# A change to a kernel

A Trainium2 kernel in raw Bass. Each change is traced through the code before it is run; then its result is given, and at the end why.

## The inputs

From the reference program:

~~~python
D_MODEL = 1024
BATCH = 1
SEQ = 512
DEPTH = 1
GRID_W = 64
CTX_LEN = 256
RET_HEADS = 4
RET_DK = 128
RET_DV = 128
RET_CHUNK = 128
WIN_HEADS = 8
WIN_KV_HEADS = 2
WIN_HEAD_DIM = 64
WINDOW = 128
WIN_BLOCK = 128
NA_HEADS = 8
NA_HEAD_DIM = 64
NA_ROWS_MAX = 8
NA_COLS = 16
N_EXPERTS = 16
EXPERT_HIDDEN = 1024
CAPACITY_FACTOR = 2
N_BRANCHES = 3
N_MOD = 6
ROPE_BASE = 10000.0
EPS = 1e-6
NEG_INF = -1e30
RET_QK = RET_HEADS * RET_DK
RET_V = RET_HEADS * RET_DV
WIN_Q = WIN_HEADS * WIN_HEAD_DIM
WIN_KV = WIN_KV_HEADS * WIN_HEAD_DIM
NA_W = NA_HEADS * NA_HEAD_DIM
IN_SPLITS = (('q_r', RET_QK), ('k_r', RET_QK), ('v_r', RET_V), ('g_r', RET_V),
             ('q_w', WIN_Q), ('k_w', WIN_KV), ('v_w', WIN_KV),
             ('q_n', NA_W), ('k_n', NA_W), ('v_n', NA_W),
             ('gates', N_BRANCHES * D_MODEL))
IN_COLS = 2 * RET_QK + 2 * RET_V + WIN_Q + 2 * WIN_KV + 3 * NA_W + N_BRANCHES * D_MODEL
KV_NAMES = ('k_r', 'v_r', 'k_w', 'v_w', 'k_n', 'v_n')
def setup_inputs(seed=0):
    out = dict(first_inputs(seed))
    for name, value in second_inputs(seed + 1).items():
        if name != "x":
            out[name + "_2"] = value
    return out
def setup_inputs(seed=0):
    import zlib
    import numpy as np
    out = dict(_drawn_inputs(seed))
    spreads = {}
    factors = {'b_mod': 2.985,
     'g_mix': 7.649,
     'g_ffn': 7.759,
     'ret_gn': 8.0,
     'win_sink': 8.0,
     'na_rpb': 8.0,
     'mla_q_norm_2': 8.0,
     'mla_kv_norm_2': 6.026,
     'gla_af_b_2': 5.416,
     'gla_ab_b_2': 5.725,
     'pool_scale_2': 4.481,
     'gla_af_w2_2': 3.973,
     'gla_ab_w2_2': 3.941,
     'gla_norm_2': 4.794}
    for name, (base, spread) in spreads.items():
        noise = np.random.default_rng([zlib.crc32(name.encode()), seed]).standard_normal(out[name].shape)
        drawn = base * np.exp(spread * noise) if base else spread * noise
        out[name] = jnp.asarray(drawn.astype(out[name].dtype))
    for name, factor in factors.items():
        out[name] = (out[name] * factor).astype(out[name].dtype)
    return out
~~~

## The kernel

This version passes the check below. Parts that the changes do not touch are left out, as marked.

~~~python
import concourse.bass as bass
from concourse import mybir
from contextlib import ExitStack
import numpy as np
P = 128
D = 1024
KT = D // P
CTX, SEQ = 256, 512
TOK = CTX + SEQ
TT = TOK // P
EPS = 1e-6
NE, CAP, FF = 16, 64, 1024
# ... lines 13 to 18 left out
ALL = ((0, 384), (384, 384))
# ... lines 20 to 23 left out
B2 = dict(q=0, kv=256, kr=384, mgate=416, px=928, pgate=1440, gq=1952, gk=2208, gv=2464, af=2976,
          ab=2992, ggate=3008, merge=3520)
LAYERS = (0, 1)
# ... lines 27 to 31 left out
def stream_plan():
    def cols(w, lead, name, c0, n):
        return [((name, t), w, lead, None, np.arange(c0 + t * P, c0 + t * P + P)) for t in range(n)]
    def rhs(w, lead, name, c0, n, per=2):
# ... lines 36 to 49 stand in the diff
            for g in (f, f + 1):
                c0 = B1["gates"] + b * D + g * P
# ... lines 52 to 65 stand in the diff
        small[0:16] = B2["af"] + np.arange(16)
        small[32:48] = B2["ab"] + np.arange(16)
# ... lines 68 to 74 stand in the diff
        ukv = np.arange(8)[:, None] * 128 + np.arange(64)[None, :]
# ... lines 76 to 89 left out
def is_split(name):
# ... lines 91 to 96 stand in the diff
PARAMS = (("bmod", 96), ("gmix", 16), ("gffn", 8), ("gfinal", 8), ("cond", 16), ("cond2", 16),
          ("retgn", 4), ("sink", 8), ("decay", 8)) + tuple(
# ... lines 99 to 131 left out
    flip = np.zeros((P, P), f)
# ... lines 133 to 142 left out
    row, col = (t // 64).astype(f), (t % 64).astype(f)
# ... lines 144 to 172 left out
def program(nc, dram, scratch, out):
# ... lines 174 to 177 left out
    plan = [p[0] for p in stream_plan()]
    rounds = padded_tiles(len(plan)) // (NSLOT * 2)
    with ExitStack() as ctx:
        def sbuf(name, cols):
            return ctx.enter_context(nc.sbuf_tensor(name, [P, cols], f32))
        with nc.sbuf_tensor("residual", [P, KT * TOK], f32) as R, nc.sbuf_tensor("hidden", [P, KT * TOK], f32) as H:
            R3, H3 = (a[:, :].rearrange("p (k t) -> p k t", k=KT) for a in (R, H))
# ... lines 185 to 187 left out
        parts = ctx.enter_context(nc.sbuf_tensor("weight_parts", [P, 4096], f32r))[:, :]
# ... lines 189 to 194 stand in the diff
            pass
        arena_parts = ctx.enter_context(nc.sbuf_tensor("arena_parts", [P, ARENA], f32r))
        small = sbuf("small", 520)
# ... lines 198 to 205 left out
        psum_full = sem("psum_full")
        group_no = {}
        def cols(*name):
            g = group_no[name]
            return psum[:, (g % 3) * 1024:(g % 3) * 1024 + 1024]
        def C(name, n=None):
            a, b = CCOL[name]
            return con[:, a:b]
        def Pm(name):
            a, b = PCOL[name]
            return par[:, a:b]
        def area(at, n):
            assert at + n <= ARENA, (at, n, ARENA)
            return arena[:, at:at + n]
        def split(ap, **kw):
            (k, v), = kw.items()
            return ap.rearrange(f"p ({k} n) -> p {k} n", **kw)
# ... lines 223 to 232 left out
        modA = split(small[:, 0:96], a=48)
        gmA = split(small[:, 96:112], a=KT)
# ... lines 235 to 241 stand in the diff
        sums = small[:, 248:264]
        esink = small[:, 264:280]
# ... lines 244 to 265 left out
            def next(self, name, n=1):
                self.seen[name] = self.seen.get(name, 0) + n
                return sem(name), self.at(self.seen[name], name)
# ... lines 269 to 271 left out
            def sig(self, name, n=1):
                self.made[name] = self.made.get(name, 0) + n
                self.last = (sem(name), self.made[name], name)
                return sem(name), n
            def read(self, *name):
                g = group_no[name]
                self.last = (psum_free[g % 3], g // 3 + 1, "slot")
                return psum_free[g % 3], 1
            def own(self):
                s, v, key = self.last
                return s, self.at(v, key)
            def written(self, *name):
                return psum_full, self.at(group_no[name] + 1, "groups")
            def taken(self, *name):
                g = group_no[name]
                return psum_free[g % 3], self.at(g // 3 + 1, "slot")
# ... lines 288 to 300 left out
        RET = 6144
# ... lines 302 to 313 left out
        WIN = 6144
# ... lines 315 to 320 left out
        NA = 6144
        nQ, nK = split(area(NA, 2048), a=4), split(area(NA + 2048, 3072), a=4)
        nV = split(area(NA + 5120, 3072), a=TT)
        AT2 = NA + 8192
# ... lines 325 to 327 left out
        MRG = 9216
# ... lines 329 to 354 left out
            return (3 * f + 2 * b + g - f) % 4
# ... lines 356 to 362 stand in the diff
            return (split(area(at, 2 * TOK), a=2), split(area(at + 2 * TOK, 2 * TOK), a=2),
# ... lines 364 to 397 left out
        M = 6144
# ... lines 399 to 425 left out
        def _(pe):
            E = Eng(pe, "pe")
            state = dict(g=0, tile=0, owed=0, ended=0, token=0)
            def group(*name):
                g = state["g"]
                group_no[name] = g
                state["g"] += 1
                if g >= 3:
                    pe.wait_ge(psum_free[g % 3], E.at(g // 3, "slot"))
                return psum[:, (g % 3) * 1024:(g % 3) * 1024 + 1024]
            def mm(o, lhsT, rhs, start, stop):
                return nc.tensor.matmul(o, lhsT, rhs, start=start, stop=stop)
            def flip(o, a):
                return nc.tensor.transpose(o, a, C("ident")[0:a.shape[0], 0:a.shape[0]])
            def refill(ins):
                if state["owed"]:
                    ins.then_inc(sem("weights_used"), state["owed"])
                    state["owed"] = 0
            def weights(*name):
                n = state["tile"]
                assert plan[n] == name, (plan[n], name)
                state["tile"] += 1
                if n % 2 == 0:
                    u = n // 2
                    pe.wait_ge(loaded[u % NSLOT], E.at(16 * (u // NSLOT + 1), "ring"))
                at = (n // 2 % NSLOT) * UNIT + (n % 2) * 1024
                return ring[:, at:at + 1024]
            def done(n=1):
                for _ in range(n):
                    state["ended"] += 1
                    if state["ended"] % 2 == 0:
                        state["owed"] += 1
# ... lines 458 to 489 left out
            def project_tokens(tiles, name):
                ps = [group(*name, p) for p in range(TT // 2)]
                for i, tile in enumerate(tiles):
# ... lines 493 to 507 left out
                        split_reader.append((sem("token_tile_used"), state["token"]))
# ... lines 509 to 536 stand in the diff
                for i, src in enumerate(srcs):
# ... lines 538 to 600 left out
            def branch_product(key, b, g, hi, lo):
                ps = group("branch", key, b, g)
                for t in range(4):
                    y_hi, y_lo = branch_high(key, b, t), branch_low(key, b, t)
                    half = (384,) * 2 if y_hi.shape[1] == TOK else (512,)
# ... lines 606 to 632 left out
            def w_out(key, tiles, chunks):
                for f in range(KT):
# ... lines 635 to 641 stand in the diff
            for t in range(4):
                project_tile(("k_r", t), ("k_r", t), ALL)
# ... lines 644 to 663 left out
            def ret_values(h):
                ps = group("rY", h)
                for pr in range(3):
                    pe.wait_ge(*E.taken("rS", h, pr))
                    n = 3 * h + pr
                    for i in range(2):
                        kt = 2 * pr + i
                        ins = mm(ps[:, 0:SEQ], rV[:, kt, h * P:(h + 1) * P], rP[:, n % 4, i * 512:(i + 1) * 512],
                                 kt == 0, kt == TT - 1)
# ... lines 673 to 684 stand in the diff
# ... lines 685 to 702 left out
# ... lines 703 to 712 stand in the diff
# ... lines 713 to 724 left out
# ... lines 725 to 730 stand in the diff
            for p in range(TT // 2):
# ... lines 732 to 737 stand in the diff
# ... lines 738 to 757 left out
            for tt in range(4):
                for k in range(KT):
# ... lines 760 to 770 stand in the diff
                ins = nc.tensor.transpose(ps[:, tt * NE:(tt + 1) * NE], eC[0:NE, tt * P:(tt + 1) * P],
                                          C("ident")[0:NE, 0:NE])
# ... lines 773 to 852 left out
            assert state["owed"] == 1 and state["tile"] % 2 == 0, state
# ... lines 854 to 873 left out
# ... lines 874 to 882 stand in the diff
                for t in range(2):
                    project_tile((("gk", l), t), ("gk", l, t), ALL)
                project_tokens([(("gv", l), i) for i in range(4)], ("gv", l))
                project_tile(("small", l), ("small", l), ALL)
                w2 = weights("decay_w2", l)
                pe.wait_ge(*E.taken("small", l))
                for d in range(2):
                    for t in range(2):
                        ps = group("decay", l, d, t)
                        for ci, (c0, n) in enumerate(ALL):
                            ins = mm(ps[:, ci * 512:ci * 512 + n], w2[32 * d:32 * d + 16, t * P:(t + 1) * P],
                                     gSM[32 * d:32 * d + 16, c0:c0 + n], True, True)
# ... lines 895 to 901 stand in the diff
                        ps = group("KT", l, d, cp)
                        for i in range(2):
                            for t in range(2):
                                c = 2 * cp + i
# ... lines 906 to 911 stand in the diff
# ... lines 912 to 924 left out
                for c in OWN_CHUNKS[l]:
                    QI, QS, KS, QZ = gChunk(c % 2)
# ... lines 927 to 950 left out
                project_tile((("ggate", l), 0), ("ggate", l, 0), own)
# ... lines 952 to 955 left out
                    project_tile((("ggate", l), t), ("ggate", l, t), own)
# ... lines 957 to 1021 left out
        def _(act):
            E = Eng(act, "act")
            act_ = nc.scalar.activation
            def square(src, k, view):
                if k >= 4:
                    act.wait_ge(*E.next("squares_added"))
                dst = nSq[:, (k - 1) % 3, :] if k else nRs
                act_(view(dst), view(src[:, k, :]), ACT.Square).then_inc(*E.sig("squares_ready"))
                if k == KT - 1:
                    E.seen["squares_added"] += 3
            def squares(src, view=lambda a: a, before=None):
                for k in range(KT):
                    if before:
                        before(k)
                    square(src, k, view)
# ... lines 1037 to 1041 left out
            def pick_tokens(c0, n):
# ... lines 1043 to 1056 stand in the diff
                for p in range(TT // 2):
                    evac((*name, p), dst[:, 2 * p:2 * p + 2, :].rearrange("p a n -> p (a n)"), n=1024)
            def shift_in(mod, col, chunks, parted=True):
                for k in range(KT):
                    act.wait_ge(*E.next("scaled_ready"))
                    if chunks is ALL:
                        act_(H3[:, k, 0:CTX], H3[:, k, 0:CTX], ACT.Identity, bias=mod[:, col + k, 1:2])
                    ins = act_(H3[:, k, CTX:TOK], H3[:, k, CTX:TOK], ACT.Identity, bias=mod[:, col + k, 0:1])
                    if not parted:
                        ins.then_inc(*E.sig("ffn_hidden_ready"))
                        continue
                    ins.then_inc(*E.sig("act_step"))
                    act.wait_ge(*E.own())
                    act_(Hhi[:, k, :], H3[:, k, :], ACT.Copy).then_inc(*E.sig("hidden_high"))
            def evac(name, dst, chunks=None, n=None, func=ACT.Copy, rows=(0, P), ahead=False, **kw):
# ... lines 1072 to 1075 left out
                src = ps[:, 0:n] if chunks is None else bank_view(ps, chunks)
                act_(dst, src, func, **kw).then_inc(*E.read(*name))
            def attention(name, pw, sink=False, before=None):
                pP, pT, _ = pw
                us = units(ATT[name])
                base = unit_base[name]
                def exps(i):
                    t, hh, qi = us[i]
                    L, _ = spans(name, qi)
# ... lines 1085 to 1109 left out
            def gates(key, chunks):
# ... lines 1111 to 1129 left out
                for k in range(KT):
                    act_(mHi[:, k, v], mMG[:, k, v], ACT.Copy).then_inc(*E.sig("merged_high"))
            act.wait_ge(*E.next("params_loaded", 16))
            act_(cond.rearrange("p a b -> p (a b)"), Pm("cond"), ACT.Silu).then_inc(*E.sig("cond_ready"))
            act_(cond2.rearrange("p a b -> p (a b)"), Pm("cond2"), ACT.Silu).then_inc(*E.sig("cond2_ready"))
            act_(lt1, Pm("decay"), ACT.Abs).then_inc(*E.sig("act_step"))
            act.wait_ge(*E.own())
            act_(lt2, lt1, ACT.Exp, scale=-1.0).then_inc(*E.sig("act_step"))
# ... lines 1138 to 1144 stand in the diff
            shift_in(modA, 0, ALL)
# ... lines 1146 to 1152 left out
            for h in range(4):
                act.wait_ge(*E.next("exponent_ready"))
# ... lines 1155 to 1161 stand in the diff
                act_(rSq[:, h, :], A3[:, h, :], ACT.Square).then_inc(*E.sig("head_squares"))
            root("ret", pick_heads(0, 4))
            act.wait_ge(*E.own())
            act_(tick[:, 0:1], C("eps"), ACT.Copy).then_inc(*E.sig("act_stage_done"))
            for t in range(4):
# ... lines 1167 to 1172 stand in the diff
            act.wait_ge(*E.own())
            act_(tick[:, 0:1], C("eps"), ACT.Copy).then_inc(*E.sig("act_stage_done"))
            for t in range(4):
# ... lines 1176 to 1179 left out
                act_(nQb[64:128, t, :], ps[64:128, 0:SEQ], ACT.Copy, scale=0.125).then_inc(*E.read("q_n", t))
# ... lines 1181 to 1186 stand in the diff
            act.wait_ge(*E.own())
            act_(tick[:, 0:1], C("eps"), ACT.Copy).then_inc(*E.sig("act_stage_done"))
# ... lines 1189 to 1198 stand in the diff
            act_(tick[:, 0:1], C("eps"), ACT.Copy).then_inc(*E.sig("act_stage_done"))
# ... lines 1200 to 1206 left out
            for tt in range(4):
# ... lines 1208 to 1213 stand in the diff
                evac((tag, "exp_gate"), eSG, n=1024, func=ACT.Silu)
# ... lines 1215 to 1223 left out
            for l in LAYERS:
                own = ALL if l == 0 else IMG
                view = (lambda a: a) if l == 0 else img
                if l == 0:
                    act.wait_ge(*E.next("ctx2_loaded", 16))
                    squares(R3, before=lambda k: act.wait_ge(*E.next("residual_ready")))
                else:
                    squares(R3, before=lambda k: act.wait_ge(*E.next("residual_updated")))
                high()
# ... lines 1233 to 1239 stand in the diff
                    evac(("gk", l, t), tok_view(gK[:, t, :], ALL), ALL, ahead=True)
                token_evac(("gv", l), gV)
                evac(("small", l), tok_view(gSM, ALL), ALL, ahead=True)
                for d in range(2):
                    for t in range(2):
                        act.wait_ge(*E.written("decay", l, d, t))
                        ps = cols("decay", l, d, t)
                        bias = Pm(("afb", "abb")[d] + str(l))[:, t:t + 1]
# ... lines 1248 to 1250 left out
                act.wait_ge(*E.next("decay_abs", 4))
# ... lines 1252 to 1263 stand in the diff
                    for cp in range(3):
                        at = d * 1536 + cp * 512
                        evac(("KT", l, d, cp), gKT[:, at:at + 512], n=512)
                def chunk_exps(c):
                    QI, QS, KS, _ = gChunk(c % 2)
# ... lines 1269 to 1275 left out
                for c in OWN_CHUNKS[l]:
# ... lines 1277 to 1281 left out
                    src = split(ps, b=2)[:, :, 0:256].rearrange("p b (t n) -> p t b n", t=2)
# ... lines 1283 to 1347 left out
        def _(dve):
            E = Eng(dve, "dve")
            V = nc.vector
            stt, tt_, ts_ = V.scalar_tensor_tensor, V.tensor_tensor, V.tensor_scalar
            def add_square(k, view=lambda a: a):
                dve.wait_ge(*E.next("squares_ready", 1 if k > 1 else 2))
                dve.wait_ge(*E.own())
                tt_(view(nRs), view(nRs), view(nSq[:, (k - 1) % 3, :]), ALU.add).then_inc(*E.sig("squares_added"))
# ... lines 1356 to 1465 left out
            def merge(key, chunks):
# ... lines 1467 to 1471 left out
                for f in range(0, KT, 2):
                    for b in range(3):
                        for g in (f, f + 1):
# ... lines 1475 to 1483 left out
                            if b:
                                ins = tt_(o, o, to, ALU.add)
                                if b == 1:
                                    ins.then_inc(*E.sig("dve_step"))
# ... lines 1488 to 1490 left out
                v = slice(0, TOK) if chunks is ALL else slice(CTX, TOK)
# ... lines 1492 to 1512 stand in the diff
            dve.wait_ge(*E.next("consts_loaded", 16))
            ts_(nsink, Pm("sink"), -1.0, None, ALU.mult)
            dve.wait_ge(*E.next("decay_ln"))
            ts_(lt2, Pm("decay"), 0.0, None, ALU.min).then_inc(*E.sig("dve_step"))
            dve.wait_ge(*E.own())
            tt_(lg, lt2, lt1, ALU.subtract).then_inc(*E.sig("dve_step"))
# ... lines 1519 to 1530 stand in the diff
            for t in range(4):
# ... lines 1532 to 1534 left out
            def exponents(h):
# ... lines 1536 to 1539 left out
                ts_(e, rDist, 0.0, lg[:, h:h + 1], ALU.max, ALU.mult).then_inc(*E.sig("dve_step"))
                dve.wait_ge(*E.own())
                tt_(e, e, x2, ALU.add).then_inc(*E.sig("exponent_ready"))
            exponents(0)
            for h in range(4):
                if h < 3:
                    exponents(h + 1)
                dve.wait_ge(*E.next("decay_ready"))
# ... lines 1548 to 1552 left out
                ins.then_inc(*E.sig("dve_step"))
                dve.wait_ge(*E.own())
                for pr in range(3):
# ... lines 1556 to 1560 left out
                    for i in range(2):
                        kt = 2 * pr + i
                        w = rCW[:, kt, :] if kt < 2 else e[:, 640 - P * (kt - 2):640 - P * (kt - 2) + 512]
# ... lines 1564 to 1573 stand in the diff
            ps = cols("stat", "ret")
            ts_(by_head(var), by_head(ps[:, 0:4 * TT]), 1.0 / P, EPS, ALU.mult, ALU.add)\
                .then_inc(*E.read("stat", "ret"))
# ... lines 1577 to 1595 left out
# ... lines 1596 to 1606 stand in the diff
            dve.wait_ge(*E.next("act_stage_done"))
            dve.wait_ge(*E.next("pool_stage_done"))
            img = lambda a: a[:, CTX:TOK]
# ... lines 1610 to 1617 left out
                V.tensor_copy(tick[:, 4:5], R3[:, f, TOK - 1:TOK]).then_inc(*E.sig("residual_ready"))
# ... lines 1619 to 1635 left out
            V.reciprocal(r16, s16).then_inc(*E.sig("dve_step"))
# ... lines 1637 to 1639 left out
# ... lines 1640 to 1645 stand in the diff
                V.max(top8[0:NE, :], a).then_inc(*E.sig("dve_step"))
                dve.wait_ge(*E.own())
                V.match_replace(b, top8[0:NE, :], a, -1.0).then_inc(*E.sig("dve_step"))
                dve.wait_ge(*E.own())
            ts_(eM[0:NE, :], eW[0:NE, (CAP // 8) % 2, :], 0.0, None, ALU.is_lt).then_inc(*E.sig("dve_step"))
# ... lines 1651 to 1653 left out
            V.tensor_tensor_scan(eC[0:NE, :], eA[0:NE, :], eM[0:NE, :], 0.0, ALU.mult, ALU.add).then_inc(*E.sig("dve_step"))
# ... lines 1655 to 1709 left out
            for q in range(4):
                dve.wait_ge(*E.written("comb", q))
                ps = cols("comb", q)
                for i in range(2):
# ... lines 1714 to 1716 left out
                    if i == 0:
                        ins.then_inc(*E.sig("residual_ready"))
                    else:
# ... lines 1720 to 1729 stand in the diff
            for k in range(KT):
                stt(R3[:, k, CTX:TOK], R3[:, k, CTX:TOK], Pm("gfinal")[:, k:k + 1], ps[:, CTX:TOK],
                    ALU.mult, ALU.mult).then_inc(*E.sig("residual_ready"))
            spread_done("final")
            for l in LAYERS:
# ... lines 1735 to 1742 stand in the diff
                    dve.wait_ge(*E.next("residual_ready", 3 * KT))
# ... lines 1744 to 1748 left out
                for d in range(2):
                    for t in range(2):
# ... lines 1751 to 1753 left out
                        bias = Pm(("afb", "abb")[d] + L)[:, t:t + 1]
# ... lines 1755 to 1781 left out
# ... lines 1782 to 1787 stand in the diff
# ... lines 1788 to 1798 left out
                def chunk_exponents(c):
                    QI, QS, KS, _ = gChunk(c % 2)
# ... lines 1801 to 1815 left out
                def chunk_products(c):
                    QI, QS, KS, QZ = gChunk(c % 2)
# ... lines 1818 to 1878 left out
                V.tensor_copy(v, ps[:, q0:q0 + qn]).then_inc(*E.sig("dve_step"))
# ... lines 1880 to 2090 left out
    plan = stream_plan()
    out = np.zeros((padded_tiles(len(plan)), P, 1024), np.float32)
    for i, (name, w, lead, rows, cols) in enumerate(plan):
# ... lines 2094 to 2131 left out
def kernel(**inputs):
# ... lines 2133 to 2148 left out
    dram = {k[3:]: nc.dram_tensor(k, v.shape, f32, kind="ExternalInput").ap() for k, v in arrays.items()}
# ... lines 2150 to 2154 left out
~~~

## The check

Each version is built for the chip and then run in the instruction-level simulator with its race detector on. The run must end, and the outputs must be finite and agree with the reference within bounds. A version can fail by a data race, a semaphore race, a deadlock, NaN or inf, wrong values, a read of memory that it has not written, or a refusal by the build. The simulator fills memory that was never written with NaN and refuses most reads of bytes that still belong to an earlier tile.

## Change 1, to the kernel above

~~~diff
--- before.py
+++ after.py
@@ -36,14 +36,21 @@
         return [((name, i), w, lead, np.arange(i * per * P, (i + 1) * per * P), np.arange(c0, c0 + n))
                 for i in range(KT // per)]
     out = []
-    for b in range(6):
-        out += rhs("w_mod", (0,), ("mod1", b), b * D, D, per=1)
+    def mod1(b):
+        return rhs("w_mod", (0,), ("mod1", b), b * D, D, per=1)
+    def mod2(l, b):
+        return rhs("mod_w_2", (l,), (("mod2", l), b), b * D, D, per=1)
+    out += mod1(0) + mod1(1)
     out += cols("w_in", (0,), "q_r", B1["q_r"], 4) + cols("w_in", (0,), "k_r", B1["k_r"], 4)
     out += rhs("w_in", (0,), "v_r", B1["v_r"], 512) + cols("w_in", (0,), "g_r", B1["g_r"], 4)
+    for b in range(2, 6):
+        out += mod1(b)
     out += [(("q_w", t), "w_in", (0,), None, B1["q_w"] + window_q_cols(t)) for t in range(4)]
     out += cols("w_in", (0,), "k_w", B1["k_w"], 1) + cols("w_in", (0,), "v_w", B1["v_w"], 1)
+    out += mod2(0, 0)
     out += cols("w_in", (0,), "q_n", B1["q_n"], 4) + cols("w_in", (0,), "k_n", B1["k_n"], 4)
     out += rhs("w_in", (0,), "v_n", B1["v_n"], 512)
+    out += mod2(0, 1)
     win_rows = np.concatenate([window_q_cols(t) for t in range(4)])
     for f in range(0, KT, 2):
         for b, w, rows in ((0, "w_ret", None), (1, "w_win", win_rows), (2, "w_na", None)):
@@ -52,14 +59,13 @@
                 out.append((("gate", b, g), "w_in", (0,), None, np.arange(c0, c0 + P)))
             out.append((("branch", b, f), w, (0,), rows, np.arange(f * P, f * P + 2 * P)))
     out += cols("w_out", (0,), "w_out", 0, KT)
+    out += mod2(0, 2)
     for j in range(PAIRS):
         for kind in ("exp_gate", "exp_up", "exp_down"):
             both = [rhs("w_" + kind, (0, 2 * j + e), (kind, j, e), 0, FF, per=1) for e in (0, 1)]
             out += [tile for k in range(KT) for tile in (both[0][k], both[1][k])]
     for l in LAYERS:
         w = "w_in_2"
-        for b in range(3):
-            out += rhs("mod_w_2", (l,), (("mod2", l), b), b * D, D, per=1)
         out += cols(w, (l,), ("gq", l), B2["gq"], 2) + cols(w, (l,), ("gk", l), B2["gk"], 2)
         out += rhs(w, (l,), ("gv", l), B2["gv"], 512)
         small = np.full(P, -1)
@@ -68,7 +74,10 @@
         small[64:96] = B2["kr"] + np.arange(32)
         out.append((("small", l), w, (l,), None, small))
         out.append((("decay_w2", l), None, (l,), None, None))
-        out += cols(w, (l,), ("mq", l), B2["q"], 2) + cols(w, (l,), ("ggate", l), B2["ggate"], 4)
+        mq = cols(w, (l,), ("mq", l), B2["q"], 2)
+        if l == 0:
+            mq = mod2(1, 0) + mq[:1] + mod2(1, 1) + mq[1:] + mod2(1, 2)
+        out += mq + cols(w, (l,), ("ggate", l), B2["ggate"], 4)
         out += cols(w, (l,), ("mkv", l), B2["kv"], 1)
         for h in (0, 4):
             out.append((("uq", l, h), "mla_w_uq_2", (l,), None, np.arange(h * 96, h * 96 + 384)))
@@ -91,6 +100,9 @@
     if name[0] == "branch" and len(name) == 4 and name[1:3] == WHOLE_BRANCH:
         return False
     return (name[0] if isinstance(name[0], str) else name[0][0]) in SPLIT
+def is_modulation(name):
+    kind = name[0] if isinstance(name[0], tuple) else (name[0],)
+    return kind[0] == "mod1" or kind[0] in (("mod2", 0), ("mod2", 1))
 def padded_tiles(n):
     per = NSLOT * (UNIT // 1024)
     return -(-n // per) * per
@@ -189,6 +201,8 @@
         parts = parts.rearrange("p (s x n) -> p s x n", s=2, x=2)
         split_tiles = [n for n, name in enumerate(plan) if is_split(name)]
         split_reader = []
+        after_modulation = [i for i, n in enumerate(split_tiles)
+                            if i and any(is_modulation(p) for p in plan[split_tiles[i - 1]:n])]
         par = sbuf("params_sb", NPAR)
         con = sbuf("consts_sb", NCONST)
         with nc.sbuf_tensor("arena", [P, ARENA], f32) as arena:
@@ -235,7 +249,6 @@
         gmF = small[:, 112:120]
         cond = split(small[:, 120:136], a=KT)
         cond2 = split(small[:, 136:152], a=KT)
-        modB = split(small[:, 152:200], a=24)
         gmB = split(small[:, 200:216], a=KT)
         pgB = split(small[:, 216:232], a=KT)
         negmax = small[:, 232:248]
@@ -356,7 +369,11 @@
         def gate_before(f, b, g):
             n = 3 * f + 2 * b + g - f - 4
             return n // 2 % 3, 2 * (n // 6) + n % 2
-        modRow = {"mod1": area(0, 6 * D), ("mod2", 0): area(MRG, 3 * D), ("mod2", 1): area(MRG, 3 * D)}
+        modB = [split(Pm("bmod2" + str(l)), a=24) for l in LAYERS]
+        modRow = {("mod1", b): area(D * b if b < 2 else RET + 19200, D) for b in range(6)}
+        modRow.update({(("mod2", 0), 0): area(WIN + 10496, D), (("mod2", 0), 1): area(AT2, D),
+                       (("mod2", 0), 2): area(RET + 19200, D)})
+        modRow.update({(("mod2", 1), b): area(D * b, D) for b in range(3)})
         nSq = split(area(ARENA - 4 * TOK, 3 * TOK), a=3)
         nRs = area(ARENA - TOK, TOK)
         def attn_area(at):
@@ -509,28 +526,24 @@
                     else:
                         split_reader.append((psum_full, state["g"]))
                     done()
-            def modulation(name, blocks, c):
-                for b in range(blocks):
-                    ps = group(name, "row", b)
-                    for k in range(KT):
-                        w = weights((name, b), k)
-                        for half in range(2):
-                            ins = mm(ps[64 * half:64 * half + 2, half * 512:(half + 1) * 512], c[:, k, :],
-                                     w[:, half * 512:(half + 1) * 512], k == 0, k == KT - 1)
-                            if half == 0:
-                                refill(ins)
-                        done()
-                    ins.then_inc(psum_full, 1)
-                pe.wait_ge(*E.taken(name, "row", blocks - 1))
-                ps = group(name)
-                for half in range(2):
-                    rows = slice(64 * half, 64 * half + 2)
-                    for i in range(4 * blocks):
-                        at = half * 512 + 2 * i
-                        ins = nc.tensor.transpose(ps[:, at:at + 2], modRow[name][rows, i * P:(i + 1) * P],
-                                                  C("ident")[rows, rows])
-                        if half == 0 and i == 0:
+            def modulation_sums(name, b, c):
+                ps = group(name, "row", b)
+                for k in range(KT):
+                    w = weights((name, b), k)
+                    for g in range(4):
+                        ins = mm(ps[32 * g:32 * g + 2, 0:256], c[:, k, :], w[:, g * 256:(g + 1) * 256],
+                                 k == 0, k == KT - 1)
+                        if g == 0:
                             refill(ins)
+                    done()
+                ins.then_inc(psum_full, 1)
+            def modulation_turn(name, b, free=True):
+                pe.wait_ge(*E.taken(name, "row", b))
+                ps = group(name, "column", b)
+                for f in range(KT):
+                    ins = flip(ps[:, 2 * f:2 * f + 2], modRow[name, b][0:2, f * P:(f + 1) * P])
+                    if free:
+                        refill(ins)
                 ins.then_inc(psum_full, 1)
             def token_sums(name, srcs, tiles):
                 ps = group("stat", name)
@@ -635,7 +648,10 @@
                     project_tile(tiles(f), ("out", key, f), chunks, first=f == 0, src=(mHi, mLo),
                                  ready="merged_parts")
             pe.wait_ge(*E.next("cond_ready"))
-            modulation("mod1", 6, cond)
+            modulation_sums("mod1", 0, cond)
+            modulation_sums("mod1", 1, cond)
+            modulation_turn("mod1", 0)
+            modulation_turn("mod1", 1)
             statistics("mix", range(TT))
             for t in range(4):
                 project_tile(("q_r", t), ("q_r", t), IMG, first=t == 0)
@@ -673,12 +689,16 @@
                 ins.then_inc(psum_full, 1)
             for h in range(4):
                 ret_scores(h)
+                if h:
+                    modulation_turn("mod1", 1 + h)
+                modulation_sums("mod1", 2 + h, cond)
                 ret_values(h)
             for h in range(4):
                 pe.wait_ge(*E.taken("rY", h))
                 ps = group("rmean", h)
                 ins = mm(ps[:, 0:SEQ], C("ones"), A3[:, h, :], True, True)
                 ins.then_inc(psum_full, 1)
+            modulation_turn("mod1", 5)
             pe.wait_ge(*E.next("head_squares", 4))
             token_sums("ret", [rSq[:, h, :] for h in range(4)], range(4))
             project_tile(("q_w", 0), ("q_w", 0), IMG)
@@ -703,10 +723,13 @@
             rotations(("q_w",), C("rot_w"), lambda t: wQ[:, t, :], range(4))
             pe.wait_ge(*E.taken("k_w"))
             rotations(("k_w",), C("rot_w"), lambda t: wK[:, CTX:TOK], range(1))
+            pe.wait_ge(*E.next("cond2_ready"))
+            modulation_sums(("mod2", 0), 0, cond2)
             pe.wait_ge(*E.next("rotated", 5))
             pe.wait_ge(*E.next("window_keys_padded"))
             pe.wait_ge(*E.next("second_keys_padded"))
             pe.wait_ge(*E.taken("v_w"))
+            modulation_turn(("mod2", 0), 0)
             def win_score(ps, t, hh, qi):
                 L, tiles = spans("win", qi)
                 q = wQ[:, t, qi * P:(qi + 1) * P]
@@ -725,6 +748,7 @@
             for t in range(4):
                 project_tile(("k_n", t), ("k_n", t), ALL)
             project_tokens([("v_n", i) for i in range(4)], ("v_n",))
+            modulation_sums(("mod2", 0), 1, cond2)
             for t in range(4):
                 pe.wait_ge(*E.taken("q_n", t))
                 pe.wait_ge(*E.taken("k_n", t))
@@ -732,6 +756,7 @@
                 pe.wait_ge(*E.taken("v_n", p))
             pe.wait_ge(*E.next("bias_ready", 8))
             pe.wait_ge(*E.next("queries_padded"))
+            modulation_turn(("mod2", 0), 1)
             def na_score(ps, t, hh, qi):
                 q = (nQ, nQb)[hh][:, t, qi * P:(qi + 1) * P]
                 k = nK[:, t, :]
@@ -760,11 +785,13 @@
                     ins = mm(ps[:, tt * NE:(tt + 1) * NE], H3[:, k, CTX + tt * P:CTX + (tt + 1) * P], eWR[:, k, :],
                              k == 0, k == KT - 1)
             ins.then_inc(psum_full, 1)
+            modulation_sums(("mod2", 0), 2, cond2)
             pe.wait_ge(*E.next("router_softmax"))
             ps = group("affT")
             for tt in range(4):
                 ins = flip(ps[0:NE, tt * P:(tt + 1) * P], aff[:, tt, :])
             ins.then_inc(psum_full, 1)
+            modulation_turn(("mod2", 0), 2, free=False)
             pe.wait_ge(*E.next("slots_ready"))
             ps = group("pos")
             for tt in range(4):
@@ -874,9 +901,6 @@
             statistics("final", range(2, TT))
             for l in LAYERS:
                 own = ALL if l == 0 else IMG
-                if l == 0:
-                    pe.wait_ge(*E.next("cond2_ready"))
-                modulation(("mod2", l), 3, cond2)
                 statistics(("pre", l), range(TT))
                 for t in range(2):
                     project_tile((("gq", l), t), ("gq", l, t), own, first=t == 0)
@@ -895,7 +919,11 @@
                         ins.then_inc(psum_full, 1)
                 done()
                 for t in range(2):
+                    if l == 0:
+                        modulation_sums(("mod2", 1), t, cond2)
                     project_tile((("mq", l), t), ("mq", l, t), own)
+                if l == 0:
+                    modulation_sums(("mod2", 1), 2, cond2)
                 pe.wait_ge(*E.next("decayed_keys", 2))
                 for d in range(2):
                     for cp in range(3):
@@ -906,6 +934,9 @@
                                 ins = flip(ps[:, (2 * i + t) * P:(2 * i + t + 1) * P],
                                            gT1[:, 2 * d + t, c * P:(c + 1) * P])
                         ins.then_inc(psum_full, 1)
+                if l == 0:
+                    for b in range(3):
+                        modulation_turn(("mod2", 1), b)
                 for p in range(TT // 2):
                     pe.wait_ge(*E.taken("gv", l, p))
                 for d in range(2):
@@ -1043,14 +1074,29 @@
                 return lambda a: a[:, c0:c0 + n]
             def pick_heads(t0, t1):
                 return lambda a: split(a, h=4)[:, :, t0:t1]
+            ahead_of = dict(owed=0, passed=0)
             def high():
                 i = E.made.get("high_written", 0)
+                if i in after_modulation[ahead_of["passed"]:]:
+                    ahead_of["owed"] += 1
+                    return
                 n = split_tiles[i]
                 act.wait_ge(loaded[n // 2 % NSLOT], 16 * (n // 2 // NSLOT + 1))
                 if i >= 2:
                     act.wait_ge(*split_reader[i - 2])
                 at = (n // 2 % NSLOT) * UNIT + (n % 2) * 1024
                 act_(parts[:, i % 2, 0, :], ring[:, at:at + 1024], ACT.Copy).then_inc(*E.sig("high_written"))
+            def high_again():
+                ahead_of["passed"] += 1
+                owed, ahead_of["owed"] = ahead_of["owed"], 0
+                for _ in range(owed):
+                    high()
+            def modulation_rows(name, b):
+                act.wait_ge(*E.written(name, "row", b))
+                ps = cols(name, "row", b)
+                for g in range(4):
+                    ins = act_(modRow[name, b][0:2, g * 256:(g + 1) * 256], ps[32 * g:32 * g + 2, 0:256], ACT.Copy)
+                ins.then_inc(*E.read(name, "row", b))
             def token_evac(name, dst):
                 for i in range(4):
                     high()
@@ -1138,7 +1184,9 @@
             act.wait_ge(*E.own())
             act_(lt1, lt2, ACT.Ln, bias=1.0).then_inc(*E.sig("decay_ln"))
             act.wait_ge(*E.next("residual_loaded", 16))
+            modulation_rows("mod1", 0)
             squares(R3)
+            modulation_rows("mod1", 1)
             high()
             high()
             root("mix", pick_tokens(0, TT))
@@ -1155,7 +1203,10 @@
                 e = rE if h % 2 == 0 else YC[:, 0:DW]
                 act_(e, e, ACT.Exp).then_inc(*E.sig("decay_ready"))
                 if h:
+                    modulation_rows("mod1", 1 + h)
                     evac(("rY", h - 1), A3[:, h - 1, :], n=512)
+            modulation_rows("mod1", 5)
+            high_again()
             evac(("rY", 3), A3[:, 3, :], n=512)
             for h in range(4):
                 act.wait_ge(*E.taken("rmean", h))
@@ -1167,6 +1218,8 @@
                 evac(("q_w", t), wQ[:, t, :], IMG, scale=0.125, ahead=True)
             evac(("k_w",), tok_view(wK, ALL), ALL, ahead=True)
             evac(("v_w",), wV.rearrange("p a n -> p (a n)"), n=TOK, ahead=True)
+            modulation_rows(("mod2", 0), 0)
+            high_again()
             act.wait_ge(*E.next("dve_stage_done"))
             act.wait_ge(*E.next("pool_stage_done"))
             attention("win", attn_area(AT1), sink=True)
@@ -1181,6 +1234,8 @@
             for t in range(4):
                 evac(("k_n", t), tok_view(nK[:, t, :], ALL), ALL, ahead=True)
             token_evac(("v_n",), nV)
+            modulation_rows(("mod2", 0), 1)
+            high_again()
             act.wait_ge(*E.next("dve_stage_done"))
             act.wait_ge(*E.next("pool_stage_done"))
             attention("na", attn_area(AT2))
@@ -1189,10 +1244,12 @@
             act.wait_ge(*E.next("dve_stage_done"))
             act.wait_ge(*E.next("pool_stage_done"))
             gates(0, IMG)
-            for f in range(KT - 2):
-                high()
             img = lambda a: a[:, CTX:TOK]
-            squares(R3, img, before=lambda k: act.wait_ge(*E.next("residual_ready")))
+            for k in range(KT):
+                if k < KT - 2:
+                    high()
+                act.wait_ge(*E.next("residual_ready"))
+                square(R3, k, img)
             root("ffn", pick_tokens(2, 4))
             shift_in(modA, 24, IMG, parted=False)
             act.wait_ge(*E.own())
@@ -1208,6 +1265,8 @@
                 ins = act_(aff[:, tt, :], ps[:, tt * NE:(tt + 1) * NE], ACT.Exp, bias=m16[:, tt:tt + 1],
                            accum_out=s16[:, tt:tt + 1])
             ins.then_inc(*E.read("router"))
+            modulation_rows(("mod2", 0), 2)
+            high_again()
             for q in (0, 2):
                 evac(("PG", q), ePG[:, 2 * q:2 * q + 2, :].rearrange("p a n -> p (a n)"), n=1024)
             def pair(tag):
@@ -1233,7 +1292,7 @@
                 high()
                 root(("pre", l), pick_tokens(0, TT))
                 act.wait_ge(*E.next("residual_saved", 16))
-                shift_in(modB, 0, ALL)
+                shift_in(modB[l], 0, ALL)
                 for t in range(2):
                     evac(("gq", l, t), tok_view(gQ[:, t, :], own), own, scale=0.125, ahead=True)
                 for t in range(2):
@@ -1252,12 +1311,18 @@
                 act_(flat, flat, ACT.Exp, scale=-1.0).then_inc(*E.sig("act_step"))
                 act.wait_ge(*E.own())
                 act_(flat, flat, ACT.Ln, bias=1.0).then_inc(*E.sig("gla_ln"))
+                if l == 0:
+                    modulation_rows(("mod2", 1), 0)
+                    high_again()
                 act.wait_ge(*E.next("scans_ready"))
                 last = gB.rearrange("p a (c n) -> p (a c) n", n=P)[:, :, P - 1:P]
                 act_(expT.rearrange("p (a b) -> p a b", b=1), last, ACT.Exp, scale=1.0 / 16)\
                     .then_inc(*E.sig("chunk_decay_ready"))
                 for t in range(2):
                     evac(("mq", l, t), tok_view(mRaw[:, t, :], own), own, ahead=True)
+                    if l == 0:
+                        modulation_rows(("mod2", 1), 1 + t)
+                        high_again()
                 act.wait_ge(*E.next("key_exponents"))
                 act_(flat, flat, ACT.Exp, scale=1.0 / 16).then_inc(*E.sig("key_decays"))
                 for d in range(2):
@@ -1492,21 +1557,13 @@
                 for k in range(KT):
                     dve.wait_ge(*E.next("merged_high"))
                     tt_(mLo[:, k, v], mMG[:, k, v], mHi[:, k, v], ALU.subtract).then_inc(*E.sig("merged_parts"))
-            def modulation(name, mod, bias, gm, gain):
-                for b in range(mod.shape[1] // 8):
-                    dve.wait_ge(*E.written(name, "row", b))
-                    ps = cols(name, "row", b)
-                    V.tensor_copy(modRow[name][0:2, b * 512:(b + 1) * 512], ps[0:2, 0:512])
-                    V.tensor_copy(modRow[name][64:66, b * 512:(b + 1) * 512], ps[64:66, 512:1024])\
-                        .then_inc(*E.read(name, "row", b))
-                dve.wait_ge(*E.written(name))
-                ps = cols(name)
-                n = mod.shape[1]
-                by_half = lambda a: a.rearrange("p (b h n) -> p b h n", h=2, n=8)
-                src = split(ps, h=2)[:, :, 0:n].rearrange("p h (b n) -> p b h n", n=8)
-                tt_(by_half(mod.rearrange("p a b -> p (a b)")), src, by_half(Pm(bias)), ALU.add)\
-                    .then_inc(*E.read(name))
-                dve.wait_ge(*E.taken(name))
+            def modulation_add(name, b, mod, bias):
+                dve.wait_ge(*E.written(name, "column", b))
+                ps = cols(name, "column", b)
+                tt_(mod[:, 8 * b:8 * b + 8, :], split(ps[:, 0:16], a=8), split(Pm(bias)[:, 16 * b:16 * b + 16], a=8),
+                    ALU.add).then_inc(*E.read(name, "column", b))
+                dve.wait_ge(*E.taken(name, "column", b))
+            def gained(gm, mod, gain):
                 stt(gm, mod[:, 8:16, :], 1.0, split(Pm(gain), a=KT), ALU.add, ALU.mult).then_inc(*E.sig("dve_step"))
                 dve.wait_ge(*E.own())
             dve.wait_ge(*E.next("params_loaded", 16))
@@ -1519,12 +1576,11 @@
             dve.wait_ge(*E.own())
             ts_(lg[:, 4:8], lg[:, 4:8], -1.0, None, ALU.mult).then_inc(*E.sig("dve_step"))
             dve.wait_ge(*E.own())
-            modulation("mod1", modA, "bmod", gmA, "gmix")
-            stt(gmF.rearrange("p (a b) -> p a b", b=1), modA[:, 32:40, 0:1], 1.0,
-                       Pm("gffn").rearrange("p (a b) -> p a b", b=1), ALU.add, ALU.mult).then_inc(*E.sig("dve_step"))
-            dve.wait_ge(*E.own())
             dve.wait_ge(*E.next("residual_loaded", 16))
             add_squares()
+            modulation_add("mod1", 0, modA, "bmod")
+            modulation_add("mod1", 1, modA, "bmod")
+            gained(gmA, modA, "gmix")
             inverse_std("mix", 0, TT, D)
             scale_and_part("mix", lambda k, c: gmA[:, k, c:c + 1])
             dve.wait_ge(*E.next("ret_tables_loaded", 16))
@@ -1564,10 +1620,15 @@
                         ins = stt(rP[:, n % 4, i * 512:(i + 1) * 512], ps[:, i * 512:(i + 1) * 512],
                                   128 ** -0.5, w, ALU.mult, ALU.mult)
                     ins.then_inc(*E.read("rS", h, pr))
+                if h:
+                    modulation_add("mod1", 1 + h, modA, "bmod")
             for h in range(4):
                 dve.wait_ge(*E.written("rmean", h))
                 ps = cols("rmean", h)
                 stt(A3[:, h, :], ps[:, 0:512], -1.0 / P, A3[:, h, :], ALU.mult, ALU.add).then_inc(*E.read("rmean", h))
+            modulation_add("mod1", 5, modA, "bmod")
+            stt(gmF.rearrange("p (a b) -> p a b", b=1), modA[:, 32:40, 0:1], 1.0,
+                       Pm("gffn").rearrange("p (a b) -> p a b", b=1), ALU.add, ALU.mult).then_inc(*E.sig("dve_step"))
             dve.wait_ge(*E.own())
             by_head = lambda a: split(a, h=4)[:, :, 0:4]
             dve.wait_ge(*E.written("stat", "ret"))
@@ -1596,11 +1657,13 @@
             V.tensor_copy(wKb[64:128, :], wK[64:128, :]).then_inc(*E.sig("dve_step"))
             dve.wait_ge(*E.own())
             V.memset(wK[64:128, :], 0.0).then_inc(*E.sig("window_keys_padded"))
+            modulation_add(("mod2", 0), 0, modB[0], "bmod20")
             attention("win", attn_area(AT1), split(YB, a=4), 0, sink=True)
             dve.wait_ge(*E.own())
             V.memset(tick[:, 1:2], 0.0).then_inc(*E.sig("dve_stage_done"))
             dve.wait_ge(*E.next("act_stage_done"))
             dve.wait_ge(*E.next("pool_stage_done"))
+            modulation_add(("mod2", 0), 1, modB[0], "bmod20")
             attention("na", attn_area(AT2), split(YC, a=4), 0)
             dve.wait_ge(*E.own())
             V.memset(tick[:, 1:2], 0.0).then_inc(*E.sig("dve_stage_done"))
@@ -1640,6 +1703,7 @@
             dve.wait_ge(*E.written("affT"))
             ps = cols("affT")
             V.tensor_copy(eW[0:NE, 0, :], ps[0:NE, 0:512]).then_inc(*E.read("affT"))
+            modulation_add(("mod2", 0), 2, modB[0], "bmod20")
             dve.wait_ge(*E.taken("affT"))
             for n in range(CAP // 8):
                 a, b = eW[0:NE, n % 2, :], eW[0:NE, (n + 1) % 2, :]
@@ -1720,10 +1784,11 @@
                         ins.then_inc(*E.read("comb", q))
                         dve.wait_ge(*E.taken("comb", q))
                         V.tensor_copy(tick[:, 4:5], R3[:, f, TOK - 1:TOK]).then_inc(*E.sig("residual_ready"))
-                if q:
-                    add_square(2 * q - 1, img)
-                    add_square(2 * q, img)
-            add_square(KT - 1, img)
+                if q >= 2:
+                    add_square(2 * q - 3, img)
+                    add_square(2 * q - 2, img)
+            for k in range(KT - 3, KT):
+                add_square(k, img)
             inverse_std("final", 2, 4, D)
             dve.wait_ge(*E.written("rstd", "final"))
             ps = cols("rstd", "final")
@@ -1735,8 +1800,8 @@
                 own = ALL if l == 0 else IMG
                 view = (lambda a: a) if l == 0 else (lambda a: a[:, CTX:TOK])
                 L = str(l)
-                modulation(("mod2", l), modB, "bmod2" + L, gmB, "pre" + L)
-                tt_(pgB, modB[:, 16:24, :], split(Pm("post" + L), a=KT), ALU.mult).then_inc(*E.sig("dve_step"))
+                gained(gmB, modB[l], "pre" + L)
+                tt_(pgB, modB[l][:, 16:24, :], split(Pm("post" + L), a=KT), ALU.mult).then_inc(*E.sig("dve_step"))
                 dve.wait_ge(*E.own())
                 if l == 0:
                     dve.wait_ge(*E.next("ctx2_loaded", 16))
@@ -1782,6 +1847,9 @@
                 for d in range(2):
                     a = flat(gT1[:, 2 * d:2 * d + 2, :])
                     tt_(a, a, flat(gK), ALU.mult).then_inc(*E.sig("decayed_keys"))
+                if l == 0:
+                    for b in range(3):
+                        modulation_add(("mod2", 1), b, modB[1], "bmod21")
                 for d, order in enumerate(SCAN):
                     for n, c in enumerate(order[:-1]):
                         dve.wait_ge(*E.written("U", l, d, c))
~~~

### Trace

**1. Hunks in order.**
- Stream plan: `mod1(0)`, `mod1(1)` first; `mod1(2..5)` after g_r; `mod2(0,b)` after v_w, v_n and w_out; `mod2(1,b)` around mq of layer 0.
- `is_modulation`, `after_modulation`: indices of split tiles that follow modulation tiles.
- `modB` moves from `small` into the parameter columns `bmod20/21`; `modRow` gets new arena places.
- PE: `modulation_sums` (four column tiles, 256 columns each) and `modulation_turn` (eight transposes), placed in the mix, retention, window, neighbourhood, router and layer 0 code.
- ACT: `high` may defer, `high_again`, `modulation_rows`; the ffn squares interleave with `high`.
- DVE: `modulation_add`, `gained`; the final `add_square` lag grows.

**2. Sums in PSUM.** `ps[32 * g:32 * g + 2, 0:256]`: g=0 uses partitions 0-1, g=3 uses 96-97, all in one bank, 1 KiB of 2 KiB. Four accumulation groups are open together. Does `start` of g=1 clear g=0? The Trainium skill's PSUM page puts the zero region at bank × written quadrants, so each g has its own. All four use full K=128, so there are no different row tiles in one bank. Starts 0/32/64/96 are legal column tiles.

**3. Rows.** ACT waits `written(name,"row",b)`. The `psum_full` increment sits on k=7, g=3; matmuls complete in order, so g=0..2 are complete too. ACT writes row columns 0, 256, 512, 768, 256 each, filling 1024. Only the last copy carries `E.read`; the ScalarE queue is strict FIFO. The PE turn waits `taken(row)` and reads all 8 × 128 columns of partitions 0:2, all written. `flip` takes `ident[0:2,0:2]`, which fits.

**4. Column order.** f=0 writes columns 0-1, f=7 columns 14-15. The add reads `ps[:, 0:16]`, `Pm(bias)[:,16b:16b+16]`. The old layout was flat index b·16 + h·8 + 2i + c, which is b·16 + 2f + c with f = 4h+i. The same order. For b=5 the bias slice ends at 96, the declared width of `bmod`. For mod2, b=2 ends at 48, and `a=24` gives pairs. Input and output coincide exactly, element by element, in `modB`, and each block is added once.

**5. Shared row at RET+19200.** Is `mod1` row 3 written while row 2 is still being turned? PE order is scores(1), turn 2, sums 3. ACT's rows 3 waits for group row3, behind column 2 in PE order. Rows 4 and 5 repeat this with turns 3 and 4. Ordered.

**6. Retention slots, three in rotation.** Groups: rS0_0-2, row2, rY0, rS1_0-2, col2, row3, rY1. rS1_1 needs row2 freed: ACT at h=1 takes exp(1) (exponent 1 was issued by DVE before its h=0 products), then rows 2. rS1_2 needs rY0, evacuated next. rS2_0 needs col2: DVE adds it after all rS1. rS2_1 needs row3, which ACT takes at h=2 after exp(2), whose exponents DVE made at h=1. At the end, rm0 reuses col4's slot, freed by DVE before its rmean loop; col5 follows rm3 in both orders. No cycle.

**7. Deferral of `high`.** First split tile: `if i` excludes i=0, and ACT calls it after rows 1, when both early blocks are consumed. For q_w, rows of mod1 5 come before `high_again`. The last mod1 unit is still owed until turn 5, which lies behind rY3, which ACT evacuates after `high_again`. Could the load of q_w wait on that owed unit? It needs unit u-NSLOT, and the owed one is u-1; that closes for any ring of two or more slots. NSLOT itself is not printed.

**8. Layer 0.** Assuming gq, gk, gv, small, mq and ggate are all split, two tiles ahead: gq0 to gk1 evacuations make gk0..gv1; four token calls make gv2, gv3, small and defer mq0 (owed 1); small makes owed 2. After rows(1,0), pass 5: two calls, mq0 made, mq1 owed. mq0's evacuation gives owed 2; pass 6 makes mq1, ggate0 owed. Then owed 2, pass 7 makes two ggate tiles. The list of seven gaps (q_w, q_n, gate, next split tile after w_out, mq0, mq1, ggate) matches the seven `high_again` calls. PE order sums0, mq0, sums1, mq1, sums2 matches ACT order rows0, mq0, rows1, mq1, rows2. `mq[:1]` starts mod2(1,1) on an odd tile; `weights` waits on even tiles only, and the unit was awaited by mq0. Total tile parity is unchanged.

**9. ffn squares on ACT.** New order: `high` (w_out 2..7) before squares 0..5. Square 4 waits `squares_added`, with w_out 7 not yet made (its `high` is at k=5). If DVE adds squares only after all eight residual updates, ACT waits for the add, DVE for out 7, PE for high 7: a deadlock. If DVE adds square 1 after an early update, it closes. The lines around `residual_ready` in that DVE loop are left out. `add_square(k, view)` exists separately and is interleaved in the final stage, so either form is possible. This stays open.

**10. Final squares.** q=2: residuals 4, 5 signalled, then adds 1, 2 needing squares 0..2; square 4 then passes. q=3: adds 3, 4 after residuals 6, 7. The tail loop covers 5, 6, 7. All seven adds occur once, with no cycle.

**11. Removed waits.** At l=1 the DVE rewrites gmB and pgB with no modulation wait in front. gmB is read by the DVE `scale_and_part` form seen for mix; pgB's reader is not printed. `modB[1]` is separate from `modB[0]`, so ACT's shift reads of layer 0 are untouched; shifts wait `scaled_ready`, which follows the adds. cond2 is awaited by PE before its new first use. gmF's `own` wait after rmean covers a later instruction on DVE, and ACT still waits `taken("rmean", h)` itself.

**12. New places.** Row (mod2,0),1 sits at AT2. ACT writes it before `dve_stage_done`, yet after the PE finished window attention, which consumed what other engines produced for it. The transposes precede the neighbourhood scores on PE, and ACT's exps wait for those. Whether a bias table or another buffer lies at AT2, WIN+10496, RET+19200 or 0..3072 at those times is decided by left-out lines.

**13. Router.** PE: router, sums 2, affT, turn. ACT: exp, rows. DVE: affT copy, then add. The orders match; `free=False` only holds the owed unit until a later refill.

**14. Weighing.** No printed line yields a fault. The riskiest new access is the reused row at RET+19200, closed by `turn` preceding the next `sums` on PE. The riskiest order is step 9, where a hang would be met first if the hidden DVE loop does not interleave. The forecast is a pass, with deadlock the main alternative.

Verdict before the run: it passes the check (chance of passing: 66 in 100).

### Result

The version passed the check. It also gave the right result on a Trainium2 chip.

## Why change 1 passed

A near version failed with a data race:

~~~text
RaceCondition: Single-core race (core 0)
WRITE(arena) without proper synchronization with prior op WRITE(arena) which is Activation instruction #6, but this WRITE is only synchronized with Activation instructions through #4.
Prior Instruction I-13083 : ACT Activation wait:S[psum_full]>=1 out=[dt.float32@arena_set+25664:[[26379, 2], [1, 256]]] in=[dt.float32@psum_set:[[4096, 2], [1, 256]], 0, 1, 0] func=ActivationFunctionType.Copy 
Current Instruction I-13087 : ACT Activation out=[dt.float32@arena_set+25611:[[26379, 128], [1, 768]]] in=[dt.float32@residual_set:[[6144, 128], [1, 768]], 0, 1, 0] func=ActivationFunctionType.Square  update:S[squares_ready]++1
~~~

From that version to this one (the hunks that bear on the fault; 12 others are left out):

~~~diff
--- before.py
+++ after.py
@@ -366,7 +371,8 @@
             return n // 2 % 3, 2 * (n // 6) + n % 2
         modB = [split(Pm("bmod2" + str(l)), a=24) for l in LAYERS]
-        modRow = {("mod1", b): area(25664 + 256 * (b % 2), 256) for b in range(6)}
-        modRow.update({(("mod2", 0), b): area(25664 + 256 * (b % 2), 256) for b in range(3)})
-        modRow.update({(("mod2", 1), b): area(23296 + 256 * b, 256) for b in range(3)})
+        modRow = {("mod1", b): area(D * b if b < 2 else RET + 19200, D) for b in range(6)}
+        modRow.update({(("mod2", 0), 0): area(WIN + 10496, D), (("mod2", 0), 1): area(AT2, D),
+                       (("mod2", 0), 2): area(RET + 19200, D)})
+        modRow.update({(("mod2", 1), b): area(D * b, D) for b in range(3)})
         nSq = split(area(ARENA - 4 * TOK, 3 * TOK), a=3)
         nRs = area(ARENA - TOK, TOK)
@@ -1081,10 +1087,14 @@
                 at = (n // 2 % NSLOT) * UNIT + (n % 2) * 1024
                 act_(parts[:, i % 2, 0, :], ring[:, at:at + 1024], ACT.Copy).then_inc(*E.sig("high_written"))
+            def high_again():
+                ahead_of["passed"] += 1
+                owed, ahead_of["owed"] = ahead_of["owed"], 0
+                for _ in range(owed):
+                    high()
             def modulation_rows(name, b):
                 act.wait_ge(*E.written(name, "row", b))
                 ps = cols(name, "row", b)
                 for g in range(4):
-                    rows = slice(32 * g, 32 * g + 2)
-                    ins = act_(modRow[name, b][rows, :], ps[rows, 0:256], ACT.Copy)
+                    ins = act_(modRow[name, b][0:2, g * 256:(g + 1) * 256], ps[32 * g:32 * g + 2, 0:256], ACT.Copy)
                 ins.then_inc(*E.read(name, "row", b))
             def token_evac(name, dst):
~~~

The easiest place to break is a row staged in arena bytes that the square sums also use. `nRs = area(ARENA - TOK, TOK)`: the message's partition step, 26379, and its write start, 25611, give columns 25611 to 26378. The near version put `mod1` row 0 at `area(25664 + 256 * (b % 2), 256)`, columns 25664 to 25919, inside `nRs`. ACT runs `modulation_rows("mod1", 0)` and then `squares(R3)`, whose k = 0 result goes to `nRs`. I-13083 is the row copy and I-13087 that Square; nothing waits between them, so the checker reports two unordered writes.

Here rows 0 and 1 lie at `area(D * b if b < 2 else RET + 19200, D)`: columns 0 to 2047, clear of the four square buffers, 23307 to 26378.

The later rows at RET + 19200, columns 25344 to 26367, do overlap `nRs` and the end of `nSq`. They are written at other times: row 2 waits at `act.wait_ge(*E.written(name, "row", b))` for a PE group issued after `statistics("mix", range(TT))`, and row ("mod2", 0), 2 for one issued after the router matmuls.

The deciding rule, that two ACT writes to the same bytes need synchronization between them, comes from the message. The Trainium skill's TensorE page calls ScalarE's queue strict FIFO; the checker does not accept queue order here. Whether the near version would go wrong on a chip is not run.

The trace in hindsight. The forecast was right, partly by reasons that miss the real risk. Steps 5 and 6 carried it: turn before the next sums, and the three-slot rotation. Step 12 left the new places to unseen lines and never set them against the printed `nSq` and `nRs`. With ARENA = 26379, known only from the message, RET + 19200 overlaps both by 267 and 757 columns, and rows 0 and 1 are clear. Step 14 named the reuse among rows, not the overlap with the squares. The pass settles step 9's possible deadlock, so the left-out DVE loop does not close that cycle, and finds no fault in step 12's placements. Steps 7, 8, 9, 11 and 12 leaned on left-out lines or assumptions.

To carry over. When a change stages small rows in a shared arena, work out each row's column range against the scratch buffers that the same engine writes next, and look for a wait between the two writes rather than relying on queue order.
